# A change to a kernel

A Trainium2 kernel in Tile. Each change is traced through the code before it is run; then its result is given, and at the end why.

## The inputs

From the reference program:

~~~python
D_MODEL = 1024
BATCH = 1
SEQ = 256
DEPTH = 2
GRID_W = 64
CTX_LEN = 256
N_MIXERS = 4
GROUP_WIDTH = D_MODEL // N_MIXERS
MIX_WIDTH = N_MIXERS * GROUP_WIDTH
HEAD_DIM = 64
HGRN_HEADS = GROUP_WIDTH // HEAD_DIM
HGRN_CHUNK = 16
CONV_WIDTH = 3
RET_HEADS = GROUP_WIDTH // HEAD_DIM
RET_CHUNK = 128
ATT_Q_HEADS = GROUP_WIDTH // HEAD_DIM
ATT_KV_HEADS = 2
ATT_GROUP = ATT_Q_HEADS // ATT_KV_HEADS
KV_WIDTH = ATT_KV_HEADS * HEAD_DIM
ATT_BLOCK_Q = 128
ROPE_THETA = 10000.0
N_EXPERT_GROUPS = 4
EXPERTS_PER_GROUP = 4
N_EXPERTS = N_EXPERT_GROUPS * EXPERTS_PER_GROUP
TOP_K_IN_GROUP = 2
D_EXPERT = D_MODEL // 2
NORM_EPS = 1e-6
SPLIT_SIZES = (GROUP_WIDTH,) * 12 + (GROUP_WIDTH, KV_WIDTH, KV_WIDTH)
IN_WIDTH = 13 * GROUP_WIDTH + 2 * KV_WIDTH
kernel_name = 'hybrid_head_group_diffusion_block'
_drawn_inputs = setup_inputs
def setup_inputs(seed: int = 0) -> dict:
    key = jax.random.key(seed)
    ks = jax.random.split(key, 24)
    def nrm(k, shape, scale):
        return jax.random.normal(k, shape, jnp.float32) * scale
    ret_base_logit = jnp.log(2.0 ** (5.0 + jnp.arange(RET_HEADS, dtype=jnp.float32)) - 1.0)
    return {
        'x': nrm(ks[0], (BATCH, SEQ, D_MODEL), 1.0),
        'c': nrm(ks[1], (BATCH, D_MODEL), 1.0),
        'ctx': nrm(ks[2], (BATCH, CTX_LEN, D_MODEL), 1.0),
        'c_ctx': nrm(ks[3], (D_MODEL,), 1.0),
        'ada_w': nrm(ks[4], (DEPTH, D_MODEL, 6 * D_MODEL), 0.5 * D_MODEL ** -0.5),
        'ada_b': nrm(ks[5], (DEPTH, 6 * D_MODEL), 0.02),
        'norm_mix': 1.0 + nrm(ks[6], (DEPTH, D_MODEL), 0.02),
        'norm_ffn': 1.0 + nrm(ks[7], (DEPTH, D_MODEL), 0.02),
        'w_in': nrm(ks[8], (DEPTH, D_MODEL, IN_WIDTH), D_MODEL ** -0.5),
        'hgrn_lb_logits': nrm(ks[9], (DEPTH, 2, GROUP_WIDTH), 0.5),
        'hgrn_norm': 1.0 + nrm(ks[10], (DEPTH, GROUP_WIDTH), 0.02),
        'conv_w': nrm(ks[11], (DEPTH, CONV_WIDTH, GROUP_WIDTH), CONV_WIDTH ** -0.5),
        'ret_decay_logit': ret_base_logit + nrm(ks[12], (DEPTH, 2, RET_HEADS), 0.1),
        'ret_norm': 1.0 + nrm(ks[13], (DEPTH, GROUP_WIDTH), 0.02),
        'q_norm': 1.0 + nrm(ks[14], (DEPTH, HEAD_DIM), 0.02),
        'k_norm': 1.0 + nrm(ks[15], (DEPTH, HEAD_DIM), 0.02),
        'w_out': nrm(ks[16], (DEPTH, MIX_WIDTH, D_MODEL), MIX_WIDTH ** -0.5),
        'router_group_w': nrm(ks[17], (DEPTH, D_MODEL, N_EXPERT_GROUPS), D_MODEL ** -0.5),
        'router_group_b': nrm(ks[18], (DEPTH, N_EXPERT_GROUPS), 0.01),
        'router_expert_w': nrm(ks[19], (DEPTH, D_MODEL, N_EXPERTS), D_MODEL ** -0.5),
        'router_expert_b': nrm(ks[20], (DEPTH, N_EXPERTS), 0.01),
        'expert_w_gate': nrm(ks[21], (DEPTH, N_EXPERTS, D_MODEL, D_EXPERT), D_MODEL ** -0.5),
        'expert_w_up': nrm(ks[22], (DEPTH, N_EXPERTS, D_MODEL, D_EXPERT), D_MODEL ** -0.5),
        'expert_w_down': nrm(ks[23], (DEPTH, N_EXPERTS, D_EXPERT, D_MODEL), D_EXPERT ** -0.5),
    }
def setup_inputs(seed=0):
    import zlib
    import numpy as np
    out = dict(_drawn_inputs(seed))
    spreads = {}
    factors = {'norm_mix': 3.121,
     'norm_ffn': 4.72,
     'hgrn_norm': 8.0,
     'ret_norm': 8.0,
     'q_norm': 8.0,
     'k_norm': 8.0,
     'router_group_b': 6.995,
     'router_expert_b': 8.0}
    for name, (base, spread) in spreads.items():
        noise = np.random.default_rng([zlib.crc32(name.encode()), seed]).standard_normal(out[name].shape)
        drawn = base * np.exp(spread * noise) if base else spread * noise
        out[name] = jnp.asarray(drawn.astype(out[name].dtype))
    for name, factor in factors.items():
        out[name] = (out[name] * factor).astype(out[name].dtype)
    return out
~~~

## The kernel

This version passes the check below. Parts that the changes do not touch are left out, as marked.

~~~python
from contextlib import ExitStack
import numpy as np
import concourse.bass as bass
import concourse.tile as tile
from concourse import mybir
from concourse.bass import ds
F32 = mybir.dt.float32
F32R = mybir.dt.float32r
BF16 = mybir.dt.bfloat16
I32 = mybir.dt.int32
U8 = mybir.dt.uint8
AF = mybir.ActivationFunctionType
OP = mybir.AluOpType
AX = mybir.AxisListType
D = 1024
NX = 256
NT = 512
DEPTH = 2
KT = D // 128
NE = 16
DE = 512
EPS = 1e-6
BLOCKS = (3, 2)
NSLAB = 19
V_ADAB, V_NMIX, V_NFFN, V_LB, V_HN, V_RN, V_CONV = 0, 48, 56, 64, 72, 74, 76
V_ROUT, V_QN, V_KN, V_DEC, V_RB = 82, 338, 402, 466, 474
V_END = 494
C_ID, C_BONE, C_SEL1, C_COS, C_SIN = 0, 128, 256, 384, 448
C_SEL20, C_PAR, C_REV4, C_SLOT, C_TRI, C_MEAN = 512, 532, 534, 538, 634, 762
C_END = 794
def host_consts():
    p = np.arange(128)
    c = np.zeros((128, C_END), np.float32)
    c[:, C_ID:C_ID + 128] = np.eye(128)
    c[:, C_BONE:C_BONE + 128] = (p[:, None] // 64 == p[None, :] // 64) / 64.0
    c[:, C_SEL1:C_SEL1 + 128] = (p[:, None] % 32 == 0)
    inv = (10000.0 ** (-np.arange(16, dtype=np.float32) / np.float32(16))).astype(np.float32)
    for ch in range(2):
        t = np.arange(128) + ch * 128
        row, col = (t // 64).astype(np.float32), (t % 64).astype(np.float32)
        ang = np.concatenate([row[:, None] * inv, col[:, None] * inv], -1).astype(np.float32)
        c[:, C_COS + 32 * ch:C_COS + 32 * ch + 32] = np.cos(ang)
        c[:, C_SIN + 32 * ch:C_SIN + 32 * ch + 32] = np.sin(ang)
    c[:, C_SEL20:C_SEL20 + 20] = (p[:, None] % 32 == np.arange(20)[None, :])
    c[:64, C_PAR + 1] = 1.0
    c[64:, C_PAR] = 1.0
    c[:, C_REV4:C_REV4 + 4] = [4, 3, 2, 1]
    c[:, C_SLOT:C_SLOT + 96] = np.arange(96)
    c[:, C_TRI:C_TRI + 128] = p[:, None] < p[None, :]
    c[:, C_MEAN:C_MEAN + 32] = 1.0 / D
    m = np.zeros((128, 7, 128), np.uint8)
    for i in range(7):
        B = 1 << i
        m[:, i] = (p[:, None] // (2 * B) == p[None, :] // (2 * B)) & (p[:, None] // B != p[None, :] // B)
    return c, m
def build(tc, xT, cT, vec, cst, msk, ada, w_in, w_out, wg, wu, wd, outT, es, dbg=None, blocks=BLOCKS):
    nc = tc.nc
    dbg = dbg or {}
    V, S, G, T = nc.vector, nc.scalar, nc.gpsimd, nc.tensor
    con = es.enter_context(tc.tile_pool(name="con", bufs=1))
    slab = es.enter_context(tc.tile_pool(name="slab", bufs=NSLAB))
    wk = es.enter_context(tc.tile_pool(name="wk", bufs=2))
    psp = es.enter_context(tc.tile_pool(name="ps", bufs=8, space=bass.MemoryType.PSUM))
    cnt = [0]
    def nm(s):
        cnt[0] += 1
        return f"{s}_{cnt[0]}"
    def sl(shape, dt=F32, name="s"):
        return slab.tile([128] + list(shape), dt, name=nm(name), tag="s")
    def ps(shape=(512,), name="ps"):
        return psp.tile([128] + list(shape), F32, name=nm(name), tag="ps")
    def wt(shape, tag, dt=F32, bufs=None):
        if tag == "t":
            return wk.tile([128, 516], F32, name=nm(tag), tag=tag, bufs=8)[:, :shape[0]]
        return wk.tile([128] + list(shape), dt, name=nm(tag), tag=tag, **({"bufs": bufs} if bufs else {}))
    def tap(name, ap, idx=None):
        if name in dbg:
            nc.scalar.dma_start(dbg[name] if idx is None else dbg[name][idx], ap)
    def mm(out, lhsT, rhs, start, stop, **kw):
        T.matmul(out, lhsT, rhs, start=start, stop=stop, **kw)
    def act(out, in_, f=AF.Copy, **kw):
        S.activation(out, in_, f, **kw)
    def tt(out, a, b, op, eng=V):
        eng.tensor_tensor(out, a, b, op=op)
    cs_raw = con.tile([128, KT, 2], F32, name="cs_raw")
    nc.scalar.dma_start(cs_raw, cT)
    cb = con.tile([128, C_END], F32, name="cb")
    vb = con.tile([128, DEPTH, V_END], F32, name="vb")
    mk = con.tile([128, 7, 128], U8, name="mk")
    nc.scalar.dma_start(vb, vec)
    nc.scalar.dma_start(cb, cst)
    nc.scalar.dma_start(mk, msk)
    ident = cb[:, C_ID:C_ID + 128]
    bone = cb[:, C_BONE:C_BONE + 128]
    sel1 = cb[:, C_SEL1:C_SEL1 + 128]
    mean32 = cb[:, C_MEAN:C_MEAN + 32]
    par = cb[:, C_PAR:C_PAR + 2]
    epst = con.tile([128, 1], F32, name="epst")
    V.memset(epst, EPS)
    tri = con.tile([128, 128], BF16, name="tri")
    ones = con.tile([128, 128], BF16, name="ones")
    G.memset(ones, 1.0)
    csil = con.tile([128, KT, 32], F32, name="csil")
    G.memset(csil, 0.0)
    sg0 = con.tile([128, KT, 2], F32, name="sg0")
    act(sg0, cs_raw, AF.Sigmoid)
    tt(csil[:, :, 0:2], cs_raw, sg0, OP.mult)
    V.tensor_copy(tri, cb[:, C_TRI:C_TRI + 128])
    plan = []
    def add(src):
        plan.append(src)
    def add_layer_mix(l):
        for u in range(7):
            for h in range(2):
                add(w_in[l, u][:, 4 * h:4 * h + 4, :])
    def add_ada(l, us):
        for u in us:
            for h in range(2):
                add(ada[l, u][:, 4 * h:4 * h + 4, :])
    def add_out(l):
        for u in range(2):
            for h in range(2):
                add(w_out[l, u][:, 4 * h:4 * h + 4, :])
    def add_exp(l):
        for e in range(NE):
            for src in (wg, wu):
                r = src[l, e].rearrange("(p j) f -> p j f", j=8)
                for h in range(2):
                    add(r[:, 4 * h:4 * h + 4, :])
            r = wd[l, e].rearrange("(p j) d -> p j d", j=4)
            for h in range(2):
                add(r[:, 2 * h:2 * h + 2, :])
    add_ada(0, range(0, 4))
    add_layer_mix(0)
    add_ada(0, range(4, 6))
    add_out(0)
    add_ada(0, range(6, 12))
    add_ada(1, range(12))
    add_exp(0)
# ... lines 140 to 142 left out
    issued, taken, tiles = [0], [0], {}
    depth = [4]
    def issue(n):
        while issued[0] < min(n, len(plan)):
            i = issued[0]
            src = plan[i]
            t = sl(src.shape[1:], name="w")
            nc.sync.dma_start(t, src)
            tiles[i] = t
            issued[0] += 1
    def take():
        i = taken[0]
        issue(i + 1)
        issue(i + 1 + depth[0])
        taken[0] += 1
        return tiles.pop(i)
    mods = [con.tile([128, 48, 2], F32, name=f"mods{l}") for l in range(DEPTH)]
    def ada_unit(l, u):
        pm = ps(name="ada")
        for h in range(2):
            w = take()
            for kk in range(4):
                k = 4 * h + kk
                M = 32 if k == 0 else 2
                for c in range(4):
                    T.matmul(pm[32 * c:32 * c + M, 0:128], csil[:, k, 0:M], w[:, kk, c * 128:(c + 1) * 128],
                             start=(k == 0), stop=(k == 7), skip_group_check=True)
        sb = wt([128], "adas")
        act(sb, pm[:, 0:128])
        pt = ps(name="adaT")
        T.transpose(pt[:, 0:128], sb, ident)
        tt(mods[l][:, 4 * u:4 * u + 4, :], pt[:, 0:128].rearrange("p (c r) -> p c r", r=32)[:, :, 0:2],
           vb[:, l, V_ADAB + 4 * u:V_ADAB + 4 * u + 4][:, :, None].to_broadcast([128, 4, 2]), OP.add)
    def gains(l, scale_kind, vofs):
        a = con.tile([128, 8, 2], F32, name=nm("gain"))
        V.scalar_tensor_tensor(a, mods[l][:, 8 * scale_kind:8 * scale_kind + 8, :], 1.0,
                               vb[:, l, vofs:vofs + 8][:, :, None].to_broadcast([128, 8, 2]),
                               op0=OP.add, op1=OP.mult)
        return a
    def rms(X, n):
        pp = ps(name="ss")
        for j in range(8):
            sq = wt([512], "t")
            act(sq[:, :n], X(j)[:, :n], AF.Square)
            g = j % 4
            mm(pp[32 * g:32 * g + 32, :n], mean32, sq[:, :n], j < 4, j >= 4)
        part = wt([512], "t")
        act(part[:, :n], pp[:, :n])
        pb = ps(name="ssb")
        mm(pb[:, :n], sel1, part[:, :n], True, True)
        r = wt([512], "t")
        act(r[:, :n], pb[:, :n], AF.Sqrt, bias=epst)
        V.reciprocal(r[:, :n], r[:, :n])
        return r
    def modulated(X, r, gain, shift, j, n, out):
        xn = wt([512], "t")
        tt(xn[:, :n], X(j)[:, :n], r[:, :n], OP.mult)
        for s in range(n // NX):
            V.tensor_scalar(out[:, s * NX:(s + 1) * NX], xn[:, s * NX:(s + 1) * NX],
                            gain[:, j, s:s + 1], shift[:, j, s:s + 1], op0=OP.mult, op1=OP.add)
    def pair(tiles_):
        return lambda j: tiles_[j // 4][:, j % 4]
    def mixers(l, X):
        full = l == 0
        NQ = NT if full else NX
        NCQ = NQ // 128
# ... lines 209 to 211 left out
        shift = m[:, 0:8, :]
        r = rms(X, NT)
        hh = [sl([4, 512], F32R, "hxh") for _ in range(2)]
        hl = [sl([4, 512], F32R, "hxl") for _ in range(2)]
        for j in range(8):
            h = wt([512], "t")
            modulated(X, r, gain, shift, j, NT, h)
            act(hh[j // 4][:, j % 4], h)
            tt(hl[j // 4][:, j % 4], h, hh[j // 4][:, j % 4].bitcast(F32), OP.subtract)
        hxh, hxl = pair(hh), pair(hl)
        def project(groups):
            for h in range(2):
                w = take()
                for k2 in range(2):
                    whi = wt([2, 512], "whi", F32R, bufs=2)
                    wlo = wt([2, 512], "wlo", F32R, bufs=2)
                    src = w[:, 2 * k2:2 * k2 + 2, :]
                    act(whi, src)
                    tt(wlo, src, whi.bitcast(F32), OP.subtract, G)
                    for kk in range(2):
                        k = 4 * h + 2 * k2 + kk
# ... lines 233 to 249 left out
        def silu_of(dst, p, n):
            s = wt([512], "t")
            act(s[:, :n], p, AF.Sigmoid)
            tt(dst, p, s[:, :n], OP.mult)
# ... lines 254 to 257 left out
        Q = sl([4, NQ], name="Q")
# ... lines 259 to 262 left out
        VS = sl([2048], name="VS")
# ... lines 264 to 267 left out
        pz = [ps(name="pz") for _ in range(4)]
        project([(pz[c], 'f', c, NT) for c in range(4)])
        Fg = sl([4, 512], name="F")
        Kp = sl([4, 512], name="K")
        if not full:
            lb = con.tile([128, 2, 4], F32, name="lb")
            dl = con.tile([128, 4], F32, name="dl")
# ... lines 275 to 285 left out
        TT = sl([2048], name="T")
# ... lines 287 to 290 left out
        B = 2
        while B <= 128:
            n = 4 * (NT // B)
            tb[B] = TT[:, o:o + n].rearrange("p (h n) -> p h n", h=4)
            o += n
            B *= 2
        def a_diag(h, ap_of=None):
            base = Am[h // 2][:, h % 2]
            dims = [[512, NCQ // 2], [384, 2], [1, 128]]
            return bass.AP(tensor=base.tensor, offset=base.offset, ap=[list(base.ap[0])] + dims)
        def a_off(h):
            return Am[h // 2][:, h % 2].rearrange("p a b -> p (a b)")[:, 0:NCQ * 256].rearrange(
                "p (a r) -> p a r", r=512)[:, :, 128:384]
        def upd(dst, Bt, hs, B, fwd_hi, n0, n1):
            nb = (n1 - n0) // (2 * B)
            v = dst[:, hs, n0:n1].rearrange("p h (n two b) -> p h n two b", two=2, b=B)
            t = Bt[:, hs, n0 // B:n1 // B].rearrange("p h (n two) -> p h n two", two=2)
            for rows, hi in ((slice(0, 64), fwd_hi), (slice(64, 128), not fwd_hi)):
                x = v[rows, :, :, 1 if hi else 0, :]
                y = t[rows, :, :, 0 if hi else 1][:, :, :, None].to_broadcast([64, 2, nb, B])
                tt(x, x, y, OP.mult)
        def level(hp, i):
            hs = slice(2 * hp, 2 * hp + 2)
            if i < 0:
                for h in (2 * hp, 2 * hp + 1):
                    p = ps([NCQ, 128], name="sc")
                    for c in range(NCQ):
                        ck = slice(128 * c, 128 * c + 128)
                        mm(p[:, c], Kp[:, h, ck], Q[:, h, ck], True, True)
                    act(a_diag(h), p.rearrange("p (a b) t -> p a b t", b=2))
                tt(Q[:, hs], Q[:, hs], Fg[:, hs, :NQ], OP.mult)
                return
            B = 1 << i
            x = Qt[:, hs].rearrange("p h (n two b) -> p (h n) two b", two=2, b=B)
            y = Q[:, hs].rearrange("p h (n two b) -> p (h n) two b", two=2, b=B)
            G.tensor_tensor(x, y, par[:, None, :, None].to_broadcast([128, NQ // B, 2, B]), op=OP.mult)
            for h in (2 * hp, 2 * hp + 1):
                p = ps([NCQ, 128], name="sc")
                for c in range(NCQ):
                    sc = c if B < 128 else c
                    tcx = c if B < 128 else c ^ 1
                    mm(p[:, c], Kp[:, h, 128 * sc:128 * sc + 128], Qt[:, h, 128 * tcx:128 * tcx + 128], True, True)
                pv = p.rearrange("p (a b) t -> p a b t", b=2)
                if B < 128:
                    V.copy_predicated(a_diag(h), mk[:, i][:, None, None, :].to_broadcast([128, NCQ // 2, 2, 128]), pv)
                else:
                    act(a_off(h), p.rearrange("p (a b) t -> p a (b t)", b=2))
            if B < 128:
                upd(Q, tb[B], hs, B, True, 0, NQ)
                upd(Kp, tb[B], hs, B, False, 0, NT)
                t = tb[B][:, hs].rearrange("p h (n two) -> p h n two", two=2)
                tt(tb[2 * B][:, hs], t[:, :, :, 0], t[:, :, :, 1], OP.mult)
            else:
                upd(Q, tb[B], hs, B, True, 0, NX)
                upd(Kp, tb[B], hs, B, False, NX, NT)
                for h in (2 * hp, 2 * hp + 1):
                    p = ps([2, 256], name="xc")
                    for c in range(2):
                        mm(p[:, c], Kp[:, h, NX + 128 * c:NX + 128 * c + 128], Q[:, h, 0:NX], True, True)
                    act(Ac[:, h], p)
        for i in range(-1, 8):
            for hp in range(2):
                level(hp, i)
        def head_out(hp, p, gofs, sg, kidx):
            sq = wt([512], "t")
            act(sq[:, :NQ], p, AF.Square)
            pm = ps(name="hn")
            mm(pm[:, :NQ], bone, sq[:, :NQ], True, True)
            rs = wt([512], "t")
            act(rs[:, :NQ], pm[:, :NQ], AF.Sqrt, bias=epst)
            V.reciprocal(rs[:, :NQ], rs[:, :NQ])
            V.scalar_tensor_tensor(rs[:, :NQ], p, vb[:, l, gofs + hp:gofs + hp + 1], rs[:, :NQ],
                                   op0=OP.mult, op1=OP.mult)
            tt(mx(kidx)[:, :NQ], rs[:, :NQ], sg, OP.mult)
        pa = [ps(name="pa") for _ in range(4)]
        project([(pa[ch], 't', ch, 0, 0, 512) if (full or ch < 2) else (pa[ch][:, 256:512], 't', ch, 0, 256, 512)
                 for ch in range(4)])
        ar = sl([4, 512], name="attr")
# ... lines 369 to 410 left out
        QK = sl([3, 512], name="qkT")
        for c3 in range(3):
            p = ps(name="aT")
            nch = 4 if (full or c3 == 2) else 2
            for c in range(nch):
                T.transpose(p[:, 128 * c:128 * c + 128], an[:, c, 128 * c3:128 * c3 + 128], ident)
            act(QK[:, c3, :128 * nch], p[:, :128 * nch])
        pos = [ps(name="ao") for _ in range(2)]
        for h in range(4):
            kv = h // 2
            rows = slice(64 * kv, 64 * kv + 64)
            PA = sl([6, 256], name="PT")
            PT, PC = PA[:, 0:4], PA[:, 4:6]
            jobs = [(0, c) for c in range(2)] + ([(1, c) for c in range(2)] if full else [])
            for s, c in jobs:
                k0 = NX * s
                nk = NT - k0
                p = ps(name="as")
                mm(p[:, :nk], QK[rows, h % 2, NX * s + 128 * c:NX * s + 128 * c + 128], QK[rows, 2, k0:NT], True, True)
                st = wt([4], "ast", bufs=4)
                V.tensor_reduce(st[:, 0:1], p[:, :nk], axis=AX.X, op=OP.max)
                V.tensor_scalar(st[:, 1:2], st[:, 0:1], -0.125, None, op0=OP.mult)
                pe = wt([512], "t")
                act(pe[:, :nk], p[:, :nk], AF.Exp, scale=0.125, bias=st[:, 1:2], accum_out=st[:, 2:3])
                V.reciprocal(st[:, 3:4], st[:, 2:3])
                V.tensor_scalar(pe[:, :nk], pe[:, :nk], st[:, 3:4], None, op0=OP.mult)
                pt = ps(name="pT")
                for q in range(nk // 128):
                    T.transpose(pt[:, 128 * q:128 * q + 128], pe[:, 128 * q:128 * q + 128], ident)
                dst = (PT if s == 0 else PC)[:, :, 128 * c:128 * c + 128]
                V.tensor_copy(dst, pt[:, :nk].rearrange("p (q t) -> p q t", t=128))
# ... lines 442 to 445 left out
            if full:
                for q in range(2):
                    mm(po[orow, NX:NT], ar[:, 2 + q, 384 + 64 * kv:448 + 64 * kv], PC[:, q], q == 0, q == 1)
        for hp in range(2):
            act(mx(6 + hp)[:, :NQ], pos[hp][:, :NQ])
        pr = [ps(name="pr") for _ in range(4)]
        project([(pr[c][:, :NQ], 'f', c, NQ) for c in range(2)] + [(pr[c], 'f', c, NT) for c in (2, 3)])
        RQ = sl([4, 512], name="RQK")
        RK = RQ[:, 2:4]
# ... lines 455 to 461 left out
        RV = sl([2048], name="RV")
# ... lines 463 to 468 left out
        for hp in range(2):
# ... lines 470 to 475 left out
            if full:
                for q, s in [(2, 2), (3, 3)]:
                    for h in (2 * hp, 2 * hp + 1):
                        o = slice(64 * (h % 2), 64 * (h % 2) + 64)
                        mm(p[o, NX:NT], Vh[:, s, 64 * h:64 * h + 64], Am[h // 2][:, h % 2, q], q == 2, q == 3)
            head_out(hp, p[:, :NQ], V_HN, sgh[:, hp], hp)
        lgt = con.tile([128, 3, 8], F32, name=nm("lg"))
# ... lines 483 to 486 left out
        Dm = [sl([2, 2, 384], name="Dm") for _ in range(2)]
        rel = wt([384], "t")
        G.iota(rel, pattern=[[1, 384]], base=-128, channel_multiplier=-1, allow_small_or_imprecise_dtypes=True)
        dd = sl([5, 384], name="dd")
        V.tensor_scalar(dd[:, 0], rel, 0.0, None, op0=OP.max)
# ... lines 492 to 511 left out
        CB = sl([4, 512], name="convb")
        for c in range(2):
            act(CB[:, c, :NQ], pg[2 + c][:, :NQ])
        for hp in range(2):
            p = ps(name="ro")
            PR = {}
            for h in (2 * hp, 2 * hp + 1):
# ... lines 519 to 521 left out
                for sc in range(4):
                    n = NX if sc < 2 else NQ
                    pp = ps(name="rs")
                    mm(pp[:, :n], RK[rows, hp, 128 * sc:128 * sc + 128], RQ[rows, hp, :n], True, True)
                    off = 128 * (1 - sc % 2)
                    if sc < 2:
# ... lines 528 to 537 left out
            if full:
                for sc in (2, 3):
                    for h in (2 * hp, 2 * hp + 1):
                        o = slice(64 * (h % 2), 64 * (h % 2) + 64)
                        mm(p[o, NX:NT], Vr[:, sc, 64 * h:64 * h + 64], PR[h][sc][:, NX:NT], sc == 2, sc == 3)
            head_out(hp, p[:, :NQ], V_RN, sgr[:, hp], 4 + hp)
        pc = [ps(name="pc") for _ in range(4)]
        project([(pc[c][:, :NQ], 'f', c, NQ) for c in range(4)])
        ns = NQ // NX
        for c in range(2):
            cc = wt([512], "t")
            act(cc[:, :NQ], pc[c][:, :NQ])
            u = wt([516], "t").rearrange("p (s t) -> p s t", s=2)
            G.memset(u[:, :, 0:1], 0.0)
            G.memset(u[:, :, 257:258], 0.0)
            tt(u[:, :ns, 1:257], cc[:, :NQ].rearrange("p (s t) -> p s t", s=ns),
               pc[2 + c][:, :NQ].rearrange("p (s t) -> p s t", s=ns), OP.mult)
            y = wt([512], "t")
            yv = y[:, :NQ].rearrange("p (s t) -> p s t", s=ns)
            wv = [vb[:, l, V_CONV + 3 * c + t:V_CONV + 3 * c + t + 1] for t in range(3)]
# ... lines 558 to 565 left out
        for k in (6, 7, 0, 1, 4, 5, 2, 3):
            act(pair(mh)(k)[:, :NQ], mx(k)[:, :NQ])
            tt(pair(ml)(k)[:, :NQ], mx(k)[:, :NQ], pair(mh)(k)[:, :NQ].bitcast(F32), OP.subtract)
        return pair(mh), pair(ml)
    def out_proj(l, mh, ml, X, gate):
        NQ = NT if l == 0 else NX
        for u in range(2):
            pw = [ps(name="pw") for _ in range(4)]
            for h in range(2):
                w = take()
                for k2 in range(2):
                    whi = wt([2, 512], "whi", F32R, bufs=2)
                    wlo = wt([2, 512], "wlo", F32R, bufs=2)
                    src = w[:, 2 * k2:2 * k2 + 2, :]
                    act(whi, src)
                    tt(wlo, src, whi.bitcast(F32), OP.subtract, G)
                    for kk in range(2):
                        k = 4 * h + 2 * k2 + kk
# ... lines 584 to 588 left out
            for c in range(4):
                j = 4 * u + c
                for s in range(NQ // NX):
                    V.scalar_tensor_tensor(X(j)[:, NX * s:NX * s + NX], pw[c][:, NX * s:NX * s + NX],
                                           gate[:, j, s:s + 1], X(j)[:, NX * s:NX * s + NX],
                                           op0=OP.mult, op1=OP.add)
    def moe(l, X, gate):
        n = NT if l == 0 else NX
        nch = n // 128
        nb = blocks[l]
        cap = 32 * nb
        QS = 4 * cap
        gain = gains(l, 4, V_NFFN)
        shift = mods[l][:, 24:32, :]
        r = rms(X, n)
        H = [sl([4, n], name="H") for _ in range(2)]
# ... lines 605 to 610 left out
        for j in range(8):
            g = j % 4
            mm(pp[32 * g:32 * g + 32, :n], vb[:, l, V_ROUT + 32 * j:V_ROUT + 32 * j + 32], Hp(j), j < 4, j >= 4)
        part = wt([512], "t")
        act(part[:, :n], pp[:, :n])
        pl = ps([16, 32], name="lg")
        for c in range(nch):
            mm(pl[:, c, 0:20], part[:, 128 * c:128 * c + 128], cb[:, C_SEL20:C_SEL20 + 20], True, True)
        rw = sl([20, nch, 16], name="rw")
        lgx = con.tile([128, nch, 20], F32, name=nm("lgx"))
        tt(lgx, pl[:, 0:nch, 0:20], vb[:, l, V_RB:V_RB + 20][:, None, :].to_broadcast([128, nch, 20]), OP.add)
        gl = lgx[:, :, 0:4]
        el = lgx[:, :, 4:20]
        rev = cb[:, C_REV4:C_REV4 + 4][:, None, :].to_broadcast([128, nch, 4])
        def f(i, w=4):
            return rw[:, i, :, 0:w]
        def b4(a):
            return a.to_broadcast([128, nch, 4])
        def first_max(src, mxo, oh, tmp):
            V.tensor_reduce(mxo, src, axis=AX.X, op=OP.max)
            tt(oh, src, b4(mxo), OP.is_equal)
            tt(oh, oh, rev, OP.mult)
            V.tensor_reduce(tmp, oh, axis=AX.X, op=OP.max)
            tt(oh, oh, b4(tmp), OP.is_equal)
        gmax, tmp, ohg = f(0, 1), f(1, 1), f(2)
        first_max(gl, gmax, ohg, tmp)
# ... lines 637 to 639 left out
        gs = f(4, 1)
        V.tensor_reduce(gs, ge, axis=AX.X, op=OP.add)
        gp = f(5, 1)
        V.reciprocal(gp, gs)
        sel = rw[:, 6]
        for c in range(nch):
            tt(sel[:, c].rearrange("p (g e) -> p g e", g=4), el[:, c].rearrange("p (g e) -> p g e", g=4),
               ohg[:, c][:, :, None].to_broadcast([128, 4, 4]), OP.mult)
        ing = f(7)
        V.tensor_reduce(ing, sel.rearrange("p c (g e) -> p c e g", g=4), axis=AX.X, op=OP.add)
        m1, oh1 = f(8, 1), f(9)
        first_max(ing, m1, oh1, tmp)
        in2 = f(10)
        V.scalar_tensor_tensor(in2, oh1, -3.0e38, ing, op0=OP.mult, op1=OP.add)
        m2, oh2 = f(11, 1), f(12)
        first_max(in2, m2, oh2, tmp)
        e2 = f(13, 1)
        tt(e2, m2, m1, OP.subtract)
        act(e2, e2, AF.Exp)
        w1, w2 = f(14, 1), f(15, 1)
        V.tensor_scalar(w1, e2, 1.0, None, op0=OP.add)
        V.reciprocal(w1, w1)
        tt(w1, w1, gp, OP.mult)
        tt(w2, w1, e2, OP.mult)
        both = f(16)
        tt(both, oh1, oh2, OP.add)
        tt(oh1, oh1, b4(w1), OP.mult)
        tt(oh2, oh2, b4(w2), OP.mult)
        tt(oh1, oh1, oh2, OP.add)
        msk_, comb = rw[:, 17], rw[:, 18]
        for c in range(nch):
            og = ohg[:, c][:, :, None].to_broadcast([128, 4, 4])
            tt(msk_[:, c].rearrange("p (g e) -> p g e", g=4), og, both[:, c][:, None, :].to_broadcast([128, 4, 4]), OP.mult)
            tt(comb[:, c].rearrange("p (g e) -> p g e", g=4), og, oh1[:, c][:, None, :].to_broadcast([128, 4, 4]), OP.mult)
        tap(f"comb{l}", comb)
        mb = con.tile([128, nch, 16], BF16, name=nm("mb"))
        V.tensor_copy(mb, msk_)
        pc = ps([32, 16], name="cum")
        for c in range(nch):
            for d in range(c + 1):
                mm(pc[:, c], tri if d == c else ones, mb[:, d], d == 0, d == c)
        posm = rw[:, 19]
        V.scalar_tensor_tensor(posm, pc[:, 0:nch], 1.0, msk_, op0=OP.add, op1=OP.mult)
        V.tensor_scalar(posm, posm, -1.0, None, op0=OP.add)
        TH = [sl([2, 1024], F32R, "th") for _ in range(nch // 2)]
        TL = [sl([2, 1024], F32R, "tl") for _ in range(nch // 2)]
        for c in range(nch):
            for hf in range(2):
                p = ps(name="tp")
                for j in range(4):
                    T.transpose(p[:, 128 * j:128 * j + 128], Hp(4 * hf + j)[:, 128 * c:128 * c + 128], ident)
                fs = slice(512 * hf, 512 * hf + 512)
                act(TH[c // 2][:, c % 2, fs], p)
                tt(TL[c // 2][:, c % 2, fs], p, TH[c // 2][:, c % 2, fs].bitcast(F32), OP.subtract)
        iota = cb[:, C_SLOT:C_SLOT + cap][:, None, None, :].to_broadcast([128, nch, 4, cap])
        def gather(q):
            es_ = slice(4 * q, 4 * q + 4)
            Sh = sl([nch, QS], F32R, "S")
            Sw = sl([nch, QS], F32, "Sw")
            s4 = Sh.rearrange("p c (e s) -> p c e s", e=4)
            tt(s4, iota, posm[:, :, es_][:, :, :, None].to_broadcast([128, nch, 4, cap]), OP.is_equal)
            tt(Sw.rearrange("p c (e s) -> p c e s", e=4), s4.bitcast(F32),
               comb[:, :, es_][:, :, :, None].to_broadcast([128, nch, 4, cap]), OP.mult, G)
            Xg = [sl([4, QS], name="Xg") for _ in range(2)]
            for j in range(8):
                p = ps(name="gx")
                i = 0
                for t_ in (TH, TL):
                    for c in range(nch):
                        mm(p[:, :QS], t_[c // 2][:, c % 2].rearrange("p (f e) -> p f e", e=8)[:, :, j], Sh[:, c],
                           i == 0, i == 2 * nch - 1)
                        i += 1
                if j % 2:
                    act(Xg[j // 4][:, j % 4], p[:, :QS])
                else:
                    V.tensor_copy(Xg[j // 4][:, j % 4], p[:, :QS])
            Pq, ws = [], []
            Pt = sl([nb, n], F32R, "P")
            for r_ in range(nb):
                p = ps(name="pt")
                for c in range(nch):
                    T.transpose(p[:, 128 * c:128 * c + 128], Sw[:, c, 128 * r_:128 * r_ + 128], ident)
                P = Pt[:, r_]
                act(P, p[:, :n], AF.Sign)
                w = wt([1], f"wsl{r_}", bufs=2)
                V.tensor_reduce(w, p[:, :n], axis=AX.X, op=OP.add)
                Pq.append(P)
                ws.append(w)
            return pair(Xg), Pq, ws
        for q in range(4):
            Xq, Pq, ws = gather(q)
            W = {}
            outs = []
            for r_ in range(nb):
# ... lines 734 to 738 left out
                for pt, base in ((pg, 0), (pu, 2)):
                    for j in range(8):
                        for b in range(4):
                            o = 32 * (4 * r_ + b)
                            mm(pt[32 * b:32 * b + 32], Xq(j)[:, o:o + 32], W[eb[b]][base + j // 4][:, j % 4], j == 0, j == 7)
                hs = wt([512], "t")
                act(hs, pg, AF.Silu)
                tt(hs, hs, pu, OP.mult)
                p = ps(name="hT")
                for jj in range(4):
                    T.transpose(p[:, 128 * jj:128 * jj + 128], hs.rearrange("p (f e) -> p f e", e=4)[:, :, jj], ident)
                hT = wt([512], "t").rearrange("p (a b) -> p a b", a=4)
                act(hT, p.rearrange("p (a b) -> p a b", a=4))
                pd = [ps(name="d") for _ in range(2)]
                for nn in range(2):
                    for jj in range(4):
                        for b in range(4):
                            mm(pd[nn][32 * b:32 * b + 32], hT[:, jj, 32 * b:32 * b + 32],
                               W[eb[b]][4 + jj // 2][:, jj % 2, 512 * nn:512 * nn + 512], jj == 0, jj == 3)
                ohl = sl([2, 1024], F32R, "o")
                for nn in range(2):
                    fs = slice(512 * nn, 512 * nn + 512)
                    act(ohl[:, 0, fs], pd[nn], AF.Copy, scale=ws[r_])
                    V.scalar_tensor_tensor(ohl[:, 1, fs], pd[nn], ws[r_], ohl[:, 0, fs].bitcast(F32),
                                           op0=OP.mult, op1=OP.subtract)
                outs.append(ohl)
            for j in range(8):
                p = ps(name="sc")
                i = 0
                for r_ in range(nb):
                    for hl_ in range(2):
                        mm(p[:, :n], outs[r_][:, hl_, 128 * j:128 * j + 128], Pq[r_], i == 0, i == 2 * nb - 1)
                        i += 1
                for s in range(n // NX):
                    xs = X(j)[:, NX * s:NX * s + NX]
                    V.scalar_tensor_tensor(xs, p[:, NX * s:NX * s + NX], gate[:, j, s:s + 1], xs, op0=OP.mult, op1=OP.add)
    def load_x():
        t = [sl([4, 512], name="X") for _ in range(2)]
        for i in range(2):
            nc.scalar.dma_start(t[i], xT[:, 4 * i:4 * i + 4, :])
        return pair(t)
    X0 = load_x()
    for u in range(4):
        ada_unit(0, u)
    mh, ml = mixers(0, X0)
    X = load_x()
    for u in (4, 5):
        ada_unit(0, u)
    out_proj(0, mh, ml, X, mods[0][:, 16:24, :])
    for k in range(8):
        tap("x1", X(k), (slice(None), k))
    for u in range(6, 12):
        ada_unit(0, u)
    for u in range(12):
        ada_unit(1, u)
    moe(0, X, mods[0][:, 40:48, :])
    for k in range(8):
        tap("x2", X(k), (slice(None), k))
    mh, ml = mixers(1, X)
    out_proj(1, mh, ml, X, mods[1][:, 16:24, :])
    moe(1, X, mods[1][:, 40:48, :])
    for j in range(8):
        nc.sync.dma_start(outT[:, j], X(j)[:, :NX])
def host_arrays(i):
    f = lambda a: np.ascontiguousarray(a)
    tok = np.concatenate([i['x'][0], i['ctx'][0]], 0)
    a = {}
    a['xT'] = f(tok.T.reshape(8, 128, NT).transpose(1, 0, 2))
    a['cT'] = f(np.stack([i['c'][0], i['c_ctx']], -1).reshape(8, 128, 2).transpose(1, 0, 2))
    v = np.empty((128, DEPTH, V_END), np.float32)
    fe = lambda x: x.reshape(-1, 128).T
    lbl = i['hgrn_lb_logits'].reshape(DEPTH, 2, 4, 64).transpose(1, 3, 0, 2).reshape(128, DEPTH * 4)
    for l in range(DEPTH):
        v[:, l, V_ADAB:V_ADAB + 48] = fe(i['ada_b'][l])
        v[:, l, V_NMIX:V_NMIX + 8] = fe(i['norm_mix'][l])
        v[:, l, V_NFFN:V_NFFN + 8] = fe(i['norm_ffn'][l])
        v[:, l, V_LB:V_LB + 8] = lbl
        v[:, l, V_HN:V_HN + 2] = fe(i['hgrn_norm'][l])
        v[:, l, V_RN:V_RN + 2] = fe(i['ret_norm'][l])
        v[:, l, V_CONV:V_CONV + 6] = i['conv_w'][l].reshape(3, 2, 128).transpose(2, 1, 0).reshape(128, 6)
        r = np.zeros((128, 8, 32), np.float32)
        r[:, :, 0:4] = i['router_group_w'][l].reshape(8, 128, 4).transpose(1, 0, 2)
        r[:, :, 4:20] = i['router_expert_w'][l].reshape(8, 128, 16).transpose(1, 0, 2)
        v[:, l, V_ROUT:V_ROUT + 256] = r.reshape(128, 256)
        v[:, l, V_QN:V_QN + 64] = i['q_norm'][l][None]
        v[:, l, V_KN:V_KN + 64] = i['k_norm'][l][None]
        v[:, l, V_DEC:V_DEC + 8] = i['ret_decay_logit'][l].reshape(1, 8)
        v[:, l, V_RB:V_RB + 4] = i['router_group_b'][l][None]
        v[:, l, V_RB + 4:V_RB + 20] = i['router_expert_b'][l][None]
    a['vec'] = v
    a['cst'], a['msk'] = host_consts()
    a['ada'] = f(i['ada_w'].reshape(DEPTH, 8, 128, 12, 512).transpose(0, 3, 2, 1, 4))
    w = i['w_in']
    c = lambda s, n=256: w[:, :, s:s + n]
    z = w[:, :, 512:1024].reshape(DEPTH, D, 2, 4, 64).transpose(0, 1, 3, 2, 4).reshape(DEPTH, D, 512)
    aq = w[:, :, 3072:3328].reshape(DEPTH, D, 4, 64)[:, :, [0, 2, 1, 3]].reshape(DEPTH, D, 256)
    cols = [c(0), c(256), z, aq, c(3328), c(2048), c(2304), c(2560), c(1024), c(2816), c(1280), c(1536), c(1792)]
    a['w_in'] = f(np.concatenate(cols, -1).reshape(DEPTH, 8, 128, 7, 512).transpose(0, 3, 2, 1, 4))
    a['w_out'] = f(i['w_out'].reshape(DEPTH, 8, 128, 2, 512).transpose(0, 3, 2, 1, 4))
    a['wg'], a['wu'], a['wd'] = f(i['expert_w_gate']), f(i['expert_w_up']), f(i['expert_w_down'])
    return a
_ORDER = ['xT', 'cT', 'vec', 'cst', 'msk', 'ada', 'w_in', 'w_out', 'wg', 'wu', 'wd']
def kernel(**inputs):
    import concourse.bacc as _bacc
    import concourse.tile as _tile
    from concourse.bass_utils import run_bass_kernel_spmd as _run
    host = host_arrays({k: np.asarray(v) for k, v in inputs.items()})
    nc = _bacc.Bacc("TRN2", target_bir_lowering=False, num_devices=1)
    arrays, args = {}, []
    for name in _ORDER:
        a = host[name]
        arrays[f"in_{name}_dram"] = a
        args.append(nc.dram_tensor(f"in_{name}_dram", a.shape, mybir.dt.from_np(a.dtype), kind="ExternalInput").ap())
    args.append(nc.dram_tensor("out_0_dram", (128, 8, NX), F32, kind="ExternalOutput").ap())
    with _tile.TileContext(nc) as tc, ExitStack() as es:
        build(tc, *args, es)
    r = _run(nc, [arrays], core_ids=[0])
    got = np.asarray(r.results[0]["out_0_dram"])
    return np.ascontiguousarray(got.transpose(1, 0, 2).reshape(D, NX).T)[None]
~~~

## The check

Each version is built for the chip and then run in the instruction-level simulator with its race detector on. The run must end, and the outputs must be finite and agree with the reference within bounds. A version can fail by a data race, a semaphore race, a deadlock, NaN or inf, wrong values, a read of memory that it has not written, or a refusal by the build. The simulator fills memory that was never written with NaN and refuses most reads of bytes that still belong to an earlier tile. Tile gives a tile its slot at its first write; tiles of one tag take their slots in the order in which the code first writes them, while other ready work may be reordered; a deadlock over slots is found when the kernel is built. The race detector takes semaphore waits and drains, with what follows from them, as order. Queue order serves between TensorE's matmuls and transposes, except in the row-tile case below; on another engine it does not order a compute instruction's write after an earlier compute instruction's read, whatever the distance. It also counts as data races, when nothing orders them, two engines on one PSUM bank and 32-partition quadrant, reads included; two matmuls from different row tiles of one tiling mode into one bank and quadrant; and two Pool instructions in which different Q7 cores both read or both write the same 16 partitions, the cores being counted from each operand's start partition. A wait on an engine's compute instruction covers its earlier compute instructions. Most reads of SBUF or PSUM bytes last written under another tensor's name are refused, padding included.

## Change 1, to the kernel above

~~~diff
--- before.py
+++ after.py
@@ -100,6 +100,8 @@
     tri = con.tile([128, 128], BF16, name="tri")
     ones = con.tile([128, 128], BF16, name="ones")
     G.memset(ones, 1.0)
+    onec = con.tile([128, 1], F32, name="onec")
+    G.memset(onec, 1.0)
     csil = con.tile([128, KT, 32], F32, name="csil")
     G.memset(csil, 0.0)
     sg0 = con.tile([128, KT, 2], F32, name="sg0")
@@ -681,6 +683,15 @@
         posm = rw[:, 19]
         V.scalar_tensor_tensor(posm, pc[:, 0:nch], 1.0, msk_, op0=OP.add, op1=OP.mult)
         V.tensor_scalar(posm, posm, -1.0, None, op0=OP.add)
+        ovc = rw[:, 0]
+        V.tensor_scalar(rw[:, 1], posm, float(cap), None, op0=OP.is_ge)
+        tt(ovc, rw[:, 1], comb, OP.mult)
+        novr = wt([1], "novr")
+        V.tensor_reduce(novr, rw[:, 1], axis=AX.XY, op=OP.add)
+        pf = ps(name="nov")
+        mm(pf[0:1, 0:1], novr, onec, True, True)
+        flag = con.tile([1, 1], I32, name=nm("flag"))
+        V.tensor_copy(flag, pf[0:1, 0:1])
         TH = [sl([2, 1024], F32R, "th") for _ in range(nch // 2)]
         TL = [sl([2, 1024], F32R, "tl") for _ in range(nch // 2)]
         for c in range(nch):
@@ -772,6 +783,60 @@
                 for s in range(n // NX):
                     xs = X(j)[:, NX * s:NX * s + NX]
                     V.scalar_tensor_tensor(xs, p[:, NX * s:NX * s + NX], gate[:, j, s:s + 1], xs, op0=OP.mult, op1=OP.add)
+        rv = nc.values_load(flag[0:1, 0:1], min_val=0, max_val=2 * NT)
+        with tc.If(rv > 0):
+            with tc.For_i(0, NE, 1) as e:
+                for c in range(nch):
+                    hx = sl([2, 1024], name="fh")
+                    tt(hx[:, 0], TH[c // 2][:, c % 2].bitcast(F32), TL[c // 2][:, c % 2].bitcast(F32), OP.add)
+                    hv = hx[:, 0].rearrange("p (f e) -> p f e", e=8)
+                    for hf in range(2):
+                        p = ps(name="ft")
+                        for j in range(4):
+                            T.transpose(p[:, 128 * j:128 * j + 128], hv[:, :, 4 * hf + j], ident)
+                        V.tensor_copy(hx[:, 1, 512 * hf:512 * hf + 512], p)
+                    pgu = []
+                    for w_ in (wg, wu):
+                        src = w_[l, ds(e, 1)].rearrange("a (p j) f -> p (a j) f", j=8)
+                        p = ps(name="fg")
+                        for hf in range(2):
+                            w = sl([4, 512], name="fw")
+                            nc.sync.dma_start(w, src[:, 4 * hf:4 * hf + 4, :])
+                            for j in range(4):
+                                k = 4 * hf + j
+                                mm(p, hx[:, 1, 128 * k:128 * k + 128], w[:, j], k == 0, k == 7)
+                        pgu.append(p)
+                    hs = wt([512], "t")
+                    act(hs, pgu[0], AF.Silu)
+                    tt(hs, hs, pgu[1], OP.mult)
+                    p = ps(name="fT")
+                    for jj in range(4):
+                        T.transpose(p[:, 128 * jj:128 * jj + 128], hs.rearrange("p (f e) -> p f e", e=4)[:, :, jj], ident)
+                    hT = wt([512], "t")
+                    V.tensor_copy(hT, p)
+                    pd = [ps(name="fd") for _ in range(2)]
+                    src = wd[l, ds(e, 1)].rearrange("a (p j) d -> p (a j) d", j=4)
+                    for hf in range(2):
+                        w = sl([2, 1024], name="fw")
+                        nc.sync.dma_start(w, src[:, 2 * hf:2 * hf + 2, :])
+                        for j in range(2):
+                            jj = 2 * hf + j
+                            for nn in range(2):
+                                mm(pd[nn], hT[:, 128 * jj:128 * jj + 128], w[:, j, 512 * nn:512 * nn + 512], jj == 0, jj == 3)
+                    wc = wt([1], "novr")
+                    V.tensor_copy(wc, ovc[:, c, ds(e, 1)])
+                    for nn in range(2):
+                        V.tensor_scalar(hx[:, 0, 512 * nn:512 * nn + 512], pd[nn], wc, None, op0=OP.mult)
+                    s = c // 2
+                    for hf in range(2):
+                        p = ps(name="fo")
+                        for j in range(4):
+                            o = 512 * hf + 128 * j
+                            T.transpose(p[:, 128 * j:128 * j + 128], hx[:, 0, o:o + 128], ident)
+                            xs = X(4 * hf + j)[:, 128 * c:128 * c + 128]
+                            V.scalar_tensor_tensor(xs, p[:, 128 * j:128 * j + 128], gate[:, 4 * hf + j, s:s + 1], xs,
+                                                   op0=OP.mult, op1=OP.add)
+        tc.no_sync_barrier()
     def load_x():
         t = [sl([4, 512], name="X") for _ in range(2)]
         for i in range(2):
~~~

### Trace

1. Hunks in order.
- Constants: `onec` [128,1] F32 in `con`, set by `G.memset(onec, 1.0)`.
- After `posm`: `rw[:, 1]` and `rw[:, 0]` are rewritten. New are a `novr` tile in `wk` (2 buffers), a PSUM tile `pf` (tag "ps", one bank) and an I32 `flag` in `con`.
- End of `moe`: `values_load`, `tc.If`, `tc.For_i(0, NE, 1)` and an unrolled loop over `c`. It takes slab tiles `hx` and `fw`, PSUM tiles, "t" tiles and `wc` under tag "novr", and updates `X`. `tc.no_sync_barrier()` closes it.

2. Are `rw[:, 0]` and `rw[:, 1]` still needed when overwritten? They hold `gmax = f(0, 1)` and `tmp = f(1, 1)`. The last printed use of `tmp` is `first_max(in2, m2, oh2, tmp)`. `gmax` is used in the exponent part, which is left out in part but comes before `gs`. Both precede the new writes in code order, and Tile tracks WAR inside the tile. No later printed line reads index 0 or 1 under the old meaning, so the reuse is clean.

3. Are the new inputs written in full? The `is_ge` writes all [128,nch,16] of `rw[:, 1]`. `posm` was fully written by the two lines above it. `comb` is filled per `c` over four groups of four, which is all 16 columns. Thus `ovc` has no unwritten byte, although earlier only column 0 of those planes had been written.

4. Is the overflow test off by one? Chosen tokens have zero-based position; others give (pc+1)*0-1 = -1. `gather` compares with slots 0 to cap-1: 0..95 in layer 0 and 0..63 in layer 1. `posm >= cap` names exactly the tokens the gather drops, so no token counts twice. The values are small integers, exact in F32.

5. The flag chain. `novr` is the XY reduction of [128,nch,16], hence [128,1]. `mm(pf[0:1, 0:1], novr, onec, True, True)` has K=128, M=1, N=1, with both operands F32 in SBUF, and starts and stops its own group. The copy to I32 reads PSUM on VectorE and writes SBUF, which the Trainium skill's PSUM page allows. Only the element written by the matmul is read. At most two experts are chosen per token, so the count stays at or below 2*512 = 1024 = `max_val`. The scalar is legal.

6. Slab pressure: could keeping `rw`, `TH`, `TL` alive past `gather(3)` jam the 19 slots? In layer 0, while `q` is 0, X 2 + TH 2 + TL 2 + rw 1 = 7 are held, because later gathers and scatters need them. Adding Xg 2 and P 1 gives 10, and two earlier `ohl` at r_=2 give 12. That leaves 7 slots for weights.
At r_=2 the slot blocks belong to expert 2 once and expert 3 three times. Expert 2's tiles and the prefetched tiles of expert 3 share these; matmuls with j<4 need only expert 3's first gate half, and then expert 2's first half is free. So 19 is just reached, and the passing code already lives with it.

7. For q=3 the change makes 7 tiles stay as in q=0, no more. The last take may prefetch up to 4 tiles for the next layer: 12 + 4 + one `ohl` = 17 once the expert weights drain. The same count holds for q below 3, where the prefetch is the next experts. No new cyclic wait appears.

8. Slots inside the `If`. X 2, TH/TL 4, rw 1 and up to 4 prefetched tiles make 11; 8 are left once the last scatter frees the rest. One `c` trip holds one `hx` and a few `fw`; each `fw` dies after its matmuls. The prefetched DMAs were first written earlier in code order, so they need nothing from the block. For layer 1 there are fewer: nch=2, one TH and one TL. No slot deadlock follows.

9. PSUM inside: per `c`, "ft" twice, "fg" twice, "fT", "fd" twice, "fo" twice, over 8 buffers. At most about three are alive together. Each tile has its own bank. Several "ft" transposes share a bank on TensorE only, and VectorE reads after them by tracked dependence. All row tiles are full 128, so the row-tile exception does not arise.

10. Is the fallback arithmetic right, first trip (e=0, c=0)? `TH+TL` restores 1024 natural-order features per token. `hv[:, :, k]` picks feature 8f+k and is transposed into `hx[:, 1, 128k...]`. The weights view `(p j)`, j=8, puts row 8p+j on partition p, so k matches `w[:, j]` with k=4hf+j. Result `p` is [token,512]. Down: feature 4f+jj against `(p j)`, j=4, likewise.
Middle trip (e=8, c=2): `s = 1`, X columns 256..383, the context half. Last trip (e=15, c=3): columns 384..511, `s=1`. In layer 1, c runs 0..1 and s=0, inside `NX`.

11. Is `hx` read before written? Plane 0 is filled by `tt`, plane 1 by two copies of 512, both before the `fg` matmuls. Plane 0 is then overwritten by the scaled `pd`, after the "ft" transposes read it; that is a tracked WAR. The `fo` transposes cover o=0..896. Complete.

12. Operand legality. `scalar_tensor_tensor` has one PSUM input (`p`) and one SBUF tensor (`xs`). `tt(hs, hs, pgu[1])` likewise has one PSUM input. `wc` is a [128,1] SBUF scalar, copied out with the dynamic `ds(e, 1)` first. GpSimd gets no PSUM operand. The dynamic DRAM slices keep the partition in dim 0 on the SBUF side, as the Trainium skill's SBUF page demands.

13. Ordering across control flow. `flag` is read through `values_load` after its VectorE write, with that tile tracked. The loop back edge is by default a full barrier with drain and semaphore reset; Tile produces the semaphores. Weight DMAs in flight at the `If` belong to tiles read later, under tracked waits. The exact effect of `no_sync_barrier` is not printed; its position only separates what follows. The Trainium skill does not say more, and nothing printed shows an unordered pair.

14. Space: `onec`, two flags and two "novr" buffers, each padded to 32 bytes, add about 160 bytes. Slab 155648, "t" 16640, whi/wlo 16384 and the printed constants and `adas` of about 11.5 KB give about 200 KB in decimal, against about 212,800 bytes. The total cannot be completed because of left-out tags, but growth is slight.

15. Does the branch run in the check? Mean load is 64 of 96 in layer 0 and 32 of 64 in layer 1, and the earlier version agreed with the reference without a fallback. The block is probably skipped; if taken, steps 10 and 11 show correct additions.

16. Weighing: no printed line yields a certain fault. The riskiest new access is the conditional nested loop's read and update of `X`, TH and TL across blocks, closed by Tile's tracking and the loop barrier. Residual doubt lies in the control-flow builder and the tight 19 slots. The forecast is a pass.

Verdict before the run: it passes the check (chance of passing: 73 in 100).

### Result

The version deadlocked.

~~~text
DeadlockException: Deadlock detected!
Tile fh_828_5874 (needed by I-5861, BassTileConditionalBlock from kernel.py::787) is waiting for a slot of tag 's' of pool 'slab' (bufs=19); only 11 of that tag's slots are held (by X_353_2230, X_354_2231, rw_509_3414, th_516_3483, th_517_3484, tl_518_3485, tl_519_3486, w_808_5652, w_809_5654, w_810_5656, w_811_5658), but this control-flow block can't start until as many are free as its body uses.
If the tiles on a line above must be live at the same time, raise bufs= for their tag or give some of them another tag.
  line 918, in kernel: with _tile.TileContext(nc) as tc, ExitStack() as es:
~~~

## Trying a fix

The message stops `fh_828_5874`, the first `hx`, because the conditional block starts only when tag 's' has as many free slots as its body uses. Of 19, 11 are held: two `X`, `rw`, two `th`, two `tl`, and `w_808` to `w_811`, which `take` prefetched and only code after the block reads. Eight remain, and waiting frees none. The body's need is not printed, but must exceed 8. Each unrolled `c` allocates one `hx` and six `fw`, so layer 0 creates 28 tiles in one `e` trip, and several can be live together. Step 8 counted 11 and 8 rightly but took the block's need as one small live set. The repair must bound that need whatever the schedule. Allocating one `hx` and two `fw` per `e` and rewriting them caps it at 3, without more space or a changed prefetch.

~~~diff
--- before.py
+++ after.py
@@ -787,6 +787,7 @@
         with tc.If(rv > 0):
             with tc.For_i(0, NE, 1) as e:
+                hx = sl([2, 1024], name="fh")
+                fw = [sl([2048], name="fw") for _ in range(2)]
                 for c in range(nch):
-                    hx = sl([2, 1024], name="fh")
                     tt(hx[:, 0], TH[c // 2][:, c % 2].bitcast(F32), TL[c // 2][:, c % 2].bitcast(F32), OP.add)
                     hv = hx[:, 0].rearrange("p (f e) -> p f e", e=8)
@@ -801,5 +802,5 @@
                         p = ps(name="fg")
                         for hf in range(2):
-                            w = sl([4, 512], name="fw")
+                            w = fw[hf].rearrange("p (a b) -> p a b", a=4)
                             nc.sync.dma_start(w, src[:, 4 * hf:4 * hf + 4, :])
                             for j in range(4):
@@ -818,5 +819,5 @@
                     src = wd[l, ds(e, 1)].rearrange("a (p j) d -> p (a j) d", j=4)
                     for hf in range(2):
-                        w = sl([2, 1024], name="fw")
+                        w = fw[hf].rearrange("p (a b) -> p a b", a=2)
                         nc.sync.dma_start(w, src[:, 2 * hf:2 * hf + 2, :])
                         for j in range(2):
~~~

The body now has three tiles of tag 's' against eight free slots in layer 0; layer 1 holds fewer. Every rewrite of `hx` or `fw` follows its readers through tracked dependences, and each weight half is written in full before its matmuls. No space is added. The remaining risk is a fault the deadlock hid: register loading of `flag`, the nested control flow, or the barrier after it. The message names no other tag. Chance of passing: 77 in 100.

The patched version passed the check.

The pass confirms that with `hx` and two `fw` tiles the block's slots suffice and the version meets the check; it was not run on a chip. The result does not show whether the branch ran. The patch cures the fault for the check and keeps the fallback whole, giving up overlap: a weight load waits for the matmuls that read its `fw` tile before. "The repair must bound that need" overstates: freeing held slots was not tried.

## Why change 1 failed

The message gives the deciding rule: a control-flow block starts only when as many slots of a tag are free as its body uses. Before the change no tile was first written inside such a block. Each waited only for its own slot, and a prefetched weight could hold one, because the readers that free it were not behind a block. How the body's use is counted is not printed. It need not be the count of tiles made: the patched body still makes nine PSUM tiles per trip, 36 in layer 0, with eight buffers, and passes.

On a chip. The build stops while the instructions are being ordered, so no program exists and nothing reaches a chip.

The trace in hindsight. Step 8 reached the right free count, then argued "One `c` trip holds one `hx` and a few `fw`; each `fw` dies after its matmuls." It assumed without checking that the block needs only the few tiles live at once, so its conclusion "No slot deadlock follows" was false. Counting the `sl(` calls in the printed body (7 per trip, 28 over four) against 8 free would have exposed the risk, though not settled it.

Its remark that the prefetched DMAs "need nothing from the block" missed that their slots are freed only by readers after it.

Step 9 counted PSUM the same way, by what is live at once. The patched version leaves its nine tiles per trip and the two "t" tiles per trip as they were, and passes, so those tags did not block. By the end of the last scatter nothing printed before the block still needs a PSUM tile, whereas tag `s` has tiles held across the block.

To carry over. When a change puts tile allocations inside a Tile conditional or loop, count every tile the unrolled body makes per tag against the slots free at its entry. Count as held any prefetched tile whose reader comes after the block. A count above the free slots is a warning, not proof of a deadlock, as the PSUM tiles here show. Where tiles stay held across the block, lower its need, for instance by allocating a few tiles once and rewriting them, or see that enough slots are free at its entry.
